# Regrouping the four activation transposes of the seven-product FFN step, with matching reordering on the scalar, vector and tensor engines

A Trainium2 kernel in raw Bass, reviewed for correctness before it was run.

## The reference

~~~python
import math
import jax, jax.numpy as jnp
from jax import lax
import numpy as np
D_MODEL = 1024
BATCH = 1
SEQ = 256
DEPTH = 2
POOL_WINDOWS = (2, 4, 8, 16)
N_POOL_GROUPS = 4
POOL_GROUP_DIM = 64
POOL_WIDTH = N_POOL_GROUPS * POOL_GROUP_DIM
DIFF_HEADS = 6
DIFF_HEAD_DIM = 64
DIFF_V_DIM = 2 * DIFF_HEAD_DIM
DIFF_QK = 2 * DIFF_HEADS * DIFF_HEAD_DIM
DIFF_WIDTH = DIFF_HEADS * DIFF_V_DIM
DIFF_QBLOCK = 128
CONV_CH = 256
CONV_WIDTH = 31
MOBA_HEADS = 6
MOBA_HEAD_DIM = 128
MOBA_WIDTH = MOBA_HEADS * MOBA_HEAD_DIM
MOBA_BLOCK = 256
MOBA_TOPK = 3
MOBA_QCHUNK = 16
MIX_WIDTH = POOL_WIDTH + DIFF_WIDTH
AB_IN = POOL_WIDTH + 2 * DIFF_QK + DIFF_WIDTH
CD_IN = 2 * CONV_CH + 3 * MOBA_WIDTH
D_FF = -(-8 * D_MODEL // (3 * 256)) * 256
N_AB = (DEPTH + 1) // 2
N_CD = DEPTH // 2
EPS = 1e-6
NEG = -1e30
kernel_name = "hybrid_pool_diffattn_conformer_moba_trunk"
def rms_norm(x, g):
    x32 = x.astype(jnp.float32)
    y = x32 * lax.rsqrt(jnp.mean(jnp.square(x32), axis=-1, keepdims=True) + EPS)
    return (y * g).astype(x.dtype)
def layer_norm(x, g, b):
    x32 = x.astype(jnp.float32)
    mu = jnp.mean(x32, axis=-1, keepdims=True)
    var = jnp.mean(jnp.square(x32 - mu), axis=-1, keepdims=True)
    return ((x32 - mu) * lax.rsqrt(var + EPS) * g + b).astype(x.dtype)
def multiscale_pool(u, w_groups, scale):
    B_, S, _ = u.shape
    u32 = u.astype(jnp.float32)
    cs = jnp.cumsum(u32, axis=1)
    cs = jnp.concatenate([jnp.zeros_like(cs[:, :1]), cs], axis=1)
    pos = jnp.arange(S)
    outs = []
    for g, w in enumerate(POOL_WINDOWS):
        sl = slice(g * POOL_GROUP_DIM, (g + 1) * POOL_GROUP_DIM)
        c = cs[:, :, sl]
        upper = c[:, 1:]
        lower = jnp.pad(c, ((0, 0), (w - 1, 0), (0, 0)))[:, :S]
        cnt = jnp.minimum(pos + 1, w).astype(jnp.float32)[None, :, None]
        outs.append((upper - lower) / cnt - u32[:, :, sl])
    d = jnp.stack(outs, axis=2).astype(u.dtype)
    y = jnp.einsum('bsgc,gcd->bsgd', d, w_groups)
    return y.reshape(B_, S, POOL_WIDTH) * scale
def diff_attention(q, k, v, lam_params, subln_g, lam_init):
    B_, S = q.shape[:2]
    lp = lam_params.astype(jnp.float32)
    lam = jnp.exp(jnp.sum(lp[0] * lp[1])) - jnp.exp(jnp.sum(lp[2] * lp[3])) + lam_init
    kh = k.transpose(0, 2, 1, 3)
    vh = v.transpose(0, 2, 1, 3)
    nblk = S // DIFF_QBLOCK
    qb = q.reshape(B_, nblk, DIFF_QBLOCK, 2 * DIFF_HEADS, DIFF_HEAD_DIM).transpose(1, 0, 3, 2, 4)
    key_pos = jnp.arange(S)
    scale = DIFF_HEAD_DIM ** -0.5
    def block(args):
        q_blk, bi = args
        s = jnp.einsum('bhqd,bhkd->bhqk', q_blk, kh).astype(jnp.float32) * scale
        q_pos = bi * DIFF_QBLOCK + jnp.arange(DIFF_QBLOCK)
        s = jnp.where(key_pos[None, :] <= q_pos[:, None], s, NEG)
        p = jax.nn.softmax(s, axis=-1).reshape(B_, DIFF_HEADS, 2, DIFF_QBLOCK, S)
        a = p[:, :, 0] - lam * p[:, :, 1]
        return jnp.einsum('bhqk,bhkd->bhqd', a.astype(vh.dtype), vh)
    o = lax.map(block, (qb, jnp.arange(nblk)))
    o = rms_norm(o, subln_g) * (1.0 - lam_init)
    return o.transpose(1, 0, 3, 2, 4).reshape(B_, S, DIFF_WIDTH)
def conformer_conv(u, conv_w, conv_b, ln_g, ln_b):
    h = u[..., :CONV_CH] * jax.nn.sigmoid(u[..., CONV_CH:])
    h = lax.conv_general_dilated(
        h, conv_w[:, None, :], window_strides=(1,), padding=[(CONV_WIDTH - 1, 0)],
        dimension_numbers=('NWC', 'WIO', 'NWC'), feature_group_count=CONV_CH) + conv_b
    return jax.nn.silu(layer_norm(h, ln_g, ln_b))
def moba_attention(q, k, v):
    B_, S = q.shape[:2]
    Sp = -(-S // MOBA_BLOCK) * MOBA_BLOCK
    pad = ((0, 0), (0, Sp - S), (0, 0), (0, 0))
    q, k, v = [jnp.pad(t, pad).transpose(0, 2, 1, 3) for t in (q, k, v)]
    nb = Sp // MOBA_BLOCK
    topk = min(MOBA_TOPK, nb)
    k_blocks = k.reshape(B_, MOBA_HEADS, nb, MOBA_BLOCK, MOBA_HEAD_DIM)
    v_blocks = v.reshape(B_, MOBA_HEADS, nb, MOBA_BLOCK, MOBA_HEAD_DIM)
    k_mean = jnp.mean(k_blocks.astype(jnp.float32), axis=3).astype(k.dtype)
    nch = Sp // MOBA_QCHUNK
    qc = q.reshape(B_, MOBA_HEADS, nch, MOBA_QCHUNK, MOBA_HEAD_DIM).transpose(2, 0, 1, 3, 4)
    b_idx = jnp.arange(B_)[:, None, None, None]
    h_idx = jnp.arange(MOBA_HEADS)[None, :, None, None]
    blk_ids = jnp.arange(nb)
    own_off = jnp.arange(MOBA_BLOCK)
    scale = MOBA_HEAD_DIM ** -0.5
    def chunk(args):
        q_c, ci = args
        start = ci * MOBA_QCHUNK
        i = start // MOBA_BLOCK
        q_pos = start + jnp.arange(MOBA_QCHUNK)
        gate = jnp.einsum('bhqd,bhnd->bhqn', q_c, k_mean).astype(jnp.float32)
        gate = jnp.where(blk_ids < i, gate, NEG)
        _, idx = lax.top_k(gate, topk)
        valid = idx < i
        k_sel = k_blocks[b_idx, h_idx, idx]
        v_sel = v_blocks[b_idx, h_idx, idx]
        s_sel = jnp.einsum('bhqd,bhqjkd->bhqjk', q_c, k_sel).astype(jnp.float32) * scale
        s_sel = jnp.where(valid[..., None], s_sel, NEG).reshape(B_, MOBA_HEADS, MOBA_QCHUNK, topk * MOBA_BLOCK)
        k_own = lax.dynamic_slice_in_dim(k, i * MOBA_BLOCK, MOBA_BLOCK, axis=2)
        v_own = lax.dynamic_slice_in_dim(v, i * MOBA_BLOCK, MOBA_BLOCK, axis=2)
        s_own = jnp.einsum('bhqd,bhkd->bhqk', q_c, k_own).astype(jnp.float32) * scale
        s_own = jnp.where(i * MOBA_BLOCK + own_off[None, :] <= q_pos[:, None], s_own, NEG)
        p = jax.nn.softmax(jnp.concatenate([s_sel, s_own], axis=-1), axis=-1)
        p_sel = p[..., :topk * MOBA_BLOCK].reshape(B_, MOBA_HEADS, MOBA_QCHUNK, topk, MOBA_BLOCK).astype(v.dtype)
        p_own = p[..., topk * MOBA_BLOCK:].astype(v.dtype)
        return (jnp.einsum('bhqjk,bhqjkd->bhqd', p_sel, v_sel)
                + jnp.einsum('bhqk,bhkd->bhqd', p_own, v_own))
    o = lax.map(chunk, (qc, jnp.arange(nch)))
    return o.transpose(1, 0, 3, 2, 4).reshape(B_, Sp, MOBA_WIDTH)[:, :S]
def setup_inputs(seed: int = 0) -> dict:
    key = jax.random.key(seed)
    ks = jax.random.split(key, 20)
    f32 = jnp.float32
    def nrm(k, shape, s):
        return jax.random.normal(k, shape, f32) * s
    return {
        "x": nrm(ks[0], (BATCH, SEQ, D_MODEL), 1.0),
        "norm_mix_g": 1.0 + nrm(ks[1], (DEPTH, D_MODEL), 0.02),
        "norm_ffn_g": 1.0 + nrm(ks[2], (DEPTH, D_MODEL), 0.02),
        "norm_final_g": 1.0 + nrm(ks[3], (D_MODEL,), 0.02),
        "ab_w_in": nrm(ks[4], (N_AB, D_MODEL, AB_IN), D_MODEL ** -0.5),
        "ab_w_out": nrm(ks[5], (N_AB, MIX_WIDTH, D_MODEL), MIX_WIDTH ** -0.5),
        "pool_w": nrm(ks[6], (N_AB, N_POOL_GROUPS, POOL_GROUP_DIM, POOL_GROUP_DIM), POOL_GROUP_DIM ** -0.5),
        "pool_scale": 1.0 + nrm(ks[7], (N_AB, POOL_WIDTH), 0.02),
        "diff_lambda": nrm(ks[8], (N_AB, 4, DIFF_HEAD_DIM), 0.1),
        "diff_subln_g": 1.0 + nrm(ks[9], (N_AB, DIFF_V_DIM), 0.02),
        "cd_w_in": nrm(ks[10], (N_CD, D_MODEL, CD_IN), D_MODEL ** -0.5),
        "cd_w_out": nrm(ks[11], (N_CD, MIX_WIDTH, D_MODEL), MIX_WIDTH ** -0.5),
        "conv_w": nrm(ks[12], (N_CD, CONV_WIDTH, CONV_CH), CONV_WIDTH ** -0.5),
        "conv_b": nrm(ks[13], (N_CD, CONV_CH), 0.02),
        "conv_ln_g": 1.0 + nrm(ks[14], (N_CD, CONV_CH), 0.02),
        "conv_ln_b": nrm(ks[15], (N_CD, CONV_CH), 0.02),
        "ffn_w_gate": nrm(ks[16], (DEPTH, D_MODEL, D_FF), D_MODEL ** -0.5),
        "ffn_w_up": nrm(ks[17], (DEPTH, D_MODEL, D_FF), D_MODEL ** -0.5),
        "ffn_w_down": nrm(ks[18], (DEPTH, D_FF, D_MODEL), D_FF ** -0.5),
    }
def reference(x, norm_mix_g, norm_ffn_g, norm_final_g, ab_w_in, ab_w_out, pool_w, pool_scale,
              diff_lambda, diff_subln_g, cd_w_in, cd_w_out, conv_w, conv_b, conv_ln_g, conv_ln_b,
              ffn_w_gate, ffn_w_up, ffn_w_down):
    B_, S, _ = x.shape
    h = x
    for layer in range(DEPTH):
        xn = rms_norm(h, norm_mix_g[layer])
        j = layer // 2
        if layer % 2 == 0:
            proj = xn @ ab_w_in[j]
            o = POOL_WIDTH
            u_pool = proj[..., :o]
            q = proj[..., o:o + DIFF_QK].reshape(B_, S, 2 * DIFF_HEADS, DIFF_HEAD_DIM)
            k = proj[..., o + DIFF_QK:o + 2 * DIFF_QK].reshape(B_, S, 2 * DIFF_HEADS, DIFF_HEAD_DIM)
            v = proj[..., o + 2 * DIFF_QK:].reshape(B_, S, DIFF_HEADS, DIFF_V_DIM)
            lam_init = 0.8 - 0.6 * math.exp(-0.3 * layer)
            y_a = multiscale_pool(u_pool, pool_w[j], pool_scale[j])
            y_b = diff_attention(q, k, v, diff_lambda[j], diff_subln_g[j], lam_init)
            mix = jnp.concatenate([y_a, y_b], axis=-1) @ ab_w_out[j]
        else:
            proj = xn @ cd_w_in[j]
            o = 2 * CONV_CH
            u_conv = proj[..., :o]
            q = proj[..., o:o + MOBA_WIDTH].reshape(B_, S, MOBA_HEADS, MOBA_HEAD_DIM)
            k = proj[..., o + MOBA_WIDTH:o + 2 * MOBA_WIDTH].reshape(B_, S, MOBA_HEADS, MOBA_HEAD_DIM)
            v = proj[..., o + 2 * MOBA_WIDTH:].reshape(B_, S, MOBA_HEADS, MOBA_HEAD_DIM)
            y_c = conformer_conv(u_conv, conv_w[j], conv_b[j], conv_ln_g[j], conv_ln_b[j])
            y_d = moba_attention(q, k, v)
            mix = jnp.concatenate([y_c, y_d], axis=-1) @ cd_w_out[j]
        h = h + mix
        hn = rms_norm(h, norm_ffn_g[layer])
        h = h + (jax.nn.silu(hn @ ffn_w_gate[layer]) * (hn @ ffn_w_up[layer])) @ ffn_w_down[layer]
    return rms_norm(h, norm_final_g)
_drawn_inputs = setup_inputs
def setup_inputs(seed=0):
    import zlib
    import numpy as np
    out = dict(_drawn_inputs(seed))
    spreads = {}
    factors = {'norm_ffn_g': 3.253,
     'norm_final_g': 3.013,
     'pool_scale': 7.182,
     'diff_subln_g': 3.933,
     'conv_b': 5.781,
     'conv_ln_g': 8.0,
     'conv_ln_b': 8.0}
    for name, (base, spread) in spreads.items():
        noise = np.random.default_rng([zlib.crc32(name.encode()), seed]).standard_normal(out[name].shape)
        drawn = base * np.exp(spread * noise) if base else spread * noise
        out[name] = __import__('jax').numpy.asarray(drawn.astype(out[name].dtype))
    for name, factor in factors.items():
        out[name] = (out[name] * factor).astype(out[name].dtype)
    return out
~~~

## The kernel before

This version passed the check below.

Parts that the change does not touch are left out, as marked.

~~~python
import math
from contextlib import ExitStack
import concourse.bass as bass
from concourse import mybir
F32 = mybir.dt.float32
F32R = mybir.dt.float32r
BF16 = mybir.dt.bfloat16
ALU = mybir.AluOpType
ACT = mybir.ActivationFunctionType
AX_X = mybir.AxisListType.X
P = 128
HALVES = 2
EPS = 1e-6
NEG = -1e30
POOL_WINDOWS = (2, 4, 8, 16)
LAM_INIT = 0.8 - 0.6 * math.exp(-0.3 * 0)
IDENT_MADE = 3
MASK_MADE = IDENT_MADE + 3
CONSTS_MADE = MASK_MADE + 1 + sum(1 + (w - 1) for w in POOL_WINDOWS)
CONV_SWISHED = 5
SLAB = 2048
PARTED = 4
FIRST_SLABS = 2
FIRST_PARTS = 3
RAW_SLOTS = 3
SLOTS = 6
LOADS = 2
OUT_ROWS = ((2, 0, 4, 6), (2, 4, 6, 0))
NAT = (4, 5)
NCH = 11
SEVEN_AT = ((4, 8), (4, 8))
SPARE = RAW_SLOTS
def before(l, i):
    return i - 2 if i - 2 in SEVEN_AT[l] else i - 1
def half_of_acts(l, i):
    return (i + sum(i - 2 >= a for a in SEVEN_AT[l])) % 2
def places():
# ... lines 38 to 93 left out
QK_BANKS = ((0, 1), (4, 5), (4, 5))
QK_PAIR_BANKS = (4, 5)
Q_FIRST = (0, 3)
R_BANK = 2
SCORE_BANKS = ((0, 1, 2), (0, 1, 2), (6, 4, 5))
PROB_T_BANKS = ((6, 7), (6, 2), (6, 4))
POOL_BANK = 1
OUT_BANK = (3, 7, 5)
Y_BANK = ((3, 7, 6), (3, 7, 7))
def trunk(nc, x, x_cols, norm_mix_g, norm_ffn_g, norm_final_g, params_in, slabs, out):
    SEQ, D = x.shape
    KC = D // P
    POOL = 256
    DFF = 2816
    TAPS = 31
    CONV = 256
    HEADS = 6
    HD = 128
    WIDTH = HEADS * HD
    HALFD = D // 2
# ... lines 114 to 118 left out
    SLABS = len(preps)
    assert slabs.shape[0] == len(loads) and params_in.shape[1] == 4 * P + 2 * (TAPS + 4)
    def unit_no(i, half):
        return 2 * half + i
    def up_slab(l, i):
        return place["up", l, i, 0]
    def down_slab(l, i):
        return place["down", l, i]
    def seven_no(l, i):
        return len(SEVEN_AT[0]) * l + SEVEN_AT[l].index(i)
    def ends_mixed(l, a):
        return l == 0 and a == NCH - 3
    def in_seven(l, i):
        return i in SEVEN_AT[l] or i - 1 in SEVEN_AT[l]
    ctx = ExitStack()
    with ctx:
        def sb(name, shape, dt=F32):
            return ctx.enter_context(nc.sbuf_tensor(name, shape, dt))
        def sem(name):
            return ctx.enter_context(nc.semaphore(name))
# ... lines 139 to 168 left out
        with ExitStack() as mixing:
            def mix_sb(name, shape):
                return mixing.enter_context(nc.sbuf_tensor(name, shape, F32))
# ... lines 172 to 182 left out
        bank = ctx.enter_context(nc.psum_tensor("bank", [P, 8, 512], F32))
# ... lines 184 to 207 left out
        UPAD = 16
# ... lines 209 to 216 left out
        PAD = TAPS - 1
# ... lines 218 to 291 left out
        pooled = sem("pooled")
        conv_step = sem("conv_step")
        up_done = sem("up_done")
        silu_done = sem("silu_done")
        act_ready = sem("act_ready")
        act_t = sem("act_t")
        summed = sem("summed")
        at_hi = sem("at_hi")
        at_lo = sem("at_lo")
        dve_chain = sem("dve_chain")
        POWS = ([("norm", 0, 0), ("norm", 0, 1)] + [("head", j, 0) for j in range(3)]
                + [("norm", st, hf) for st in (1, 2) for hf in range(2)]
                + [("ln", 0, 0)] + [("norm", st, hf) for st in (3, 4) for hf in range(2)])
        def pow_no(kind, a, b=0):
            return POWS.index((kind, a, b)) + 1
        def slot(s):
            return s % SLOTS
        def raw_of(r, c=slice(0, SLAB)):
            return spare[:, c] if r == SPARE else raw[:, r, c]
        def norm_no(st, half=0, b=0):
            return 4 * (st - 1) + 2 * half + b
        SUMS = ("t1", "t3", "t2", "t4")
        LOW_AT = [[i for i in range(2, NCH - l) if not in_seven(l, i)] for l in range(2)]
        SEVEN_HALF, SEVEN_CHUNK, SEVEN_TURN_BANK = (0, 1, 1, 0), (1, 1, 0, 0), (7, 4, 7, 6)
        LAST_TURN_BANK = (7, 7, 6, 7)
        EDGE = (0, 1)
        LAST_ACT = (2, half_of_acts(1, NCH - 1))
        TURNED = [2 * j + half for j in EDGE for half in range(HALVES)]
        def up_no(l, i):
            return (len(EDGE) + 2) * l + EDGE.index(i) + 1
        def last_up_no(q):
            return len(EDGE) + q + 1
        def turn_no(l, n):
            return len(TURNED) * l + 4 * (len(SEVEN_AT[0]) if l else 0) + TURNED.index(n) + 1
        def seven_turn_no(l, i, j):
            return len(TURNED) * (l + 1) + 4 * seven_no(l, i) + j + 1
        def turn_bank(l, a, j):
            return (LAST_TURN_BANK if ends_mixed(l, a) else SEVEN_TURN_BANK)[j]
        def sum_no(l, n):
            i, q = divmod(n, 2)
            return (2 * (NCH - len(EDGE)) - 4 * len(SEVEN_AT[0])) * l \
                + 2 * (i - len(EDGE) - 2 * sum(a < i for a in SEVEN_AT[l])) + q + 1
        def part_no(s, p=0):
            return FIRST_SLABS * p + s + 1 if s < FIRST_SLABS else FIRST_SLABS * (FIRST_PARTS - 1) + s + 1
        block = ctx.enter_context(nc.Block())
        @block.sync
        def _(sp):
            def load(n):
                key, r, free = loads[n]
                for what, count in free or ():
                    sp.wait_ge({"lo": lo_ready, "forms": forms_ready, "sum": block_sum}[what], count)
                for b in range(2):
                    c = slice(b * SLAB // 2, (b + 1) * SLAB // 2)
                    own = n < PARTED and b == 0
                    sp.dma_start(raw_of(r, c), slabs[n, :, c])\
                        .then_inc(half_loaded[n - FIRST_SLABS] if own else raw_loaded[r], 16)
# ... lines 348 to 365 left out
            def load_all(l, part):
                for n, (key, r, free) in enumerate(loads):
                    if key[1] == l and (key[0] if key[0] in ("mix", "out") else "ffn") == part:
                        if n == 0:
                            load_first()
# ... lines 371 to 429 left out
        def _(act):
            A = nc.scalar.activation
            def split_hi(s):
                r, made = preps[s]
                act.wait_ge(raw_loaded[r], made)
# ... lines 435 to 654 left out
            def ffn_act(l):
                U = 2 * NCH * l
                def silu(i, half, p):
                    if half == 0:
                        act.wait_ge(up_done, up_no(l, i))
                    else:
                        act.wait_ge(slab_used, up_slab(l, i) + 2)
                    A(tmp_t[:, p, :], bank[:, 4 + p, 0:256], ACT.Silu).then_inc(silu_done, 1)
                def at_hi_evac(n, p, ip, half):
# ... lines 664 to 687 left out
                def pair_low(i, q):
                    if l == 0 and i == NCH - 1:
                        act.wait_ge(up_done, last_up_no(q))
                    else:
                        act.wait_ge(slab_used, up_slab(l, i) + q + 1)
                    act.wait_ge(act_ready, U + 2 * i + q - 1)
                    b = 4 + 2 * q
# ... lines 695 to 702 left out
                def chunk(i, p):
                    s = up_slab(l, i) + 3
                    pair_low(i, 0)
                    split_hi(s)
                    gate_silu(2 * i, 0)
                    split_hi(s + 1)
                    if i == 2 and SEVEN_AT[l]:
                        forms_split()
                    act_hi(2 * i, 0, p)
                    pair_low(i, 1)
                    split_hi(s + 2)
                    gate_silu(2 * i + 1, 1)
                    act_hi(2 * i + 1, 1, p)
                def second_before_seven(i, p):
                    a = i + 2
                    pair_low(i, 0)
                    split_hi(up_slab(l, i + 1) + 1)
                    gate_silu(2 * i, 0)
                    split_hi(place["down", l, i])
                    act_hi(2 * i, 0, p)
                    if i == 2:
                        forms_split()
                    pair_low(i, 1)
                    split_hi(place["b11", l, a])
                    gate_silu(2 * i + 1, 1)
                    act_hi(2 * i + 1, 1, p)
# ... lines 729 to 741 left out
                    A(forms_hi[:, :, :, :], forms[:, :, :, :], ACT.Copy).then_inc(forms_hi_ready, 1)
                def seven_copy(a):
                    act.wait_ge(slab_used, place["b11", l, a] + 1)
                    act.wait_ge(act_ready, U + 2 * a - 1)
                    A(sum_a, bank[:, 4, :], ACT.Copy).then_inc(seven_copied, 1)
                def seven_silu(a, j):
                    act.wait_ge(seven_added, 7 * seven_no(l, a) + (4, 5, 6, 7)[j])
                    if j >= 2:
                        act.wait_ge(act_ready, U + 2 * a + j - 1)
                    A(seven_tmp[j % 2], seven_out[j][:, 0:256], ACT.Silu).then_inc(silu_done, 1)
                def seven_hi(a, j):
                    act.wait_ge(act_t, seven_turn_no(l, a, j))
                    half, ip = SEVEN_HALF[j], half_of_acts(l, a + SEVEN_CHUNK[j])
                    A(actT_hi[:, half, 2 * ip:2 * ip + 2, :].rearrange("p k t -> p (k t)"),
                      bank[:, turn_bank(l, a, j), 0:256], ACT.Copy).then_inc(at_hi, 1)
                def seven(a):
                    split_hi(place["down", l, a - 1])
                    seven_copy(a)
                    split_hi(place["b22", l, a])
                    split_hi(place["b21", l, a])
                    split_sum_hi(l, a, "t4")
                    seven_silu(a, 0)
                    split_hi(place["down", l, a + 1])
                    seven_silu(a, 1)
                    seven_hi(a, 0)
                    split_hi(up_slab(l, a + 2))
                    seven_silu(a, 2)
                    seven_hi(a, 1)
                    seven_silu(a, 3)
                    if ends_mixed(l, a):
                        split_hi(up_slab(l, a + 2) + 1)
                        seven_hi(a, 2)
                    else:
                        seven_hi(a, 2)
                        split_hi(up_slab(l, a + 2) + 1)
                    seven_hi(a, 3)
                    split_hi(place["down", l, a])
                for i in range(2, NCH - 1):
                    if i + 1 in SEVEN_AT[l]:
                        chunk_before_seven(i, half_of_acts(l, i))
                    elif i + 2 in SEVEN_AT[l]:
                        if i == 2 or in_seven(l, i - 1):
                            split_hi(up_slab(l, i + 1))
                        second_before_seven(i, half_of_acts(l, i))
                    elif i in SEVEN_AT[l]:
                        seven(i)
                    elif not in_seven(l, i):
                        chunk(i, half_of_acts(l, i))
                        if i + 3 in SEVEN_AT[l]:
                            split_hi(up_slab(l, i + 2))
                last = NCH - 1
                nxt, st = place["end", l], 2 * l + 2
                if l == 0:
                    pair_low(last, 0)
                split_his(nxt - 1)
                gate_silu(2 * last, 0)
                act_hi(2 * last, 0, LAST_ACT[l])
                if l == 0:
                    pair_low(last, 1)
                gate_silu(2 * last + 1, 1)
# ... lines 802 to 835 left out
        def _(dve):
            V = nc.vector
# ... lines 838 to 863 left out
            def cols_los(*ks):
                for k in ks:
                    if k == 0:
                        dve.wait_ge(cols_loaded[0], 16)
                        V.tensor_scalar(xT_hi[:, :, 0, :], x_in[0].rearrange("p (n t) -> p n t", n=HALVES), gcol[:, 0:1],
                                        None, ALU.mult).then_inc(col0_hi, 1)
                        dve.wait_ge(col0_hi, 1)
                    else:
# ... lines 872 to 887 left out
            def norm_add(st, half):
                for b in range(2):
# ... lines 890 to 895 left out
                    if st == 4:
                        dve.wait_ge(gain_loaded, 16 * st)
                        dve.wait_ge(h_added, 4 * (st - 1) + 2 * half + b + 1)
                        V.tensor_tensor(gained[:, b, :], hp, gain[:, b * HALFD:(b + 1) * HALFD],
                                        ALU.mult).then_inc(gain_used, 1)
            def norm_scale(st, half, meanwhile=None):
                n = 4 * st + 2 * half
                dve.wait_ge(squared, n + 1)
# ... lines 904 to 924 left out
            def last_columns():
# ... lines 926 to 929 left out
                dve.wait_ge(squared, 19)
                V.tensor_scalar(meansq[:, 1:2], sumsq[:, 2:3], EPS, None, ALU.add).then_inc(dve_chain, 1)
                chain[0] += 1
                dve.wait_ge(edge_done, 1)
# ... lines 934 to 1124 left out
            def mix1_dve():
# ... lines 1126 to 1181 left out
                link(last)
                V.tensor_scalar(meansq[:, 2:4], mv[:, :, 1], EPS, None, ALU.add).then_inc(pow_asked, 1)
                normalize(2)
                y_lo_evac(1, 1)
# ... lines 1186 to 1210 left out
            def ffn_dve(l):
                U = 2 * NCH * l
# ... lines 1213 to 1216 left out
                def at_lo_evac(n, np_, ip, half):
                    dve.wait_ge(at_hi, U + n + 1)
                    hi = actT_hi[:, half, 2 * ip:2 * ip + 2, :].rearrange("p k t -> p (k t)")
                    lo = actT_lo[:, half, 2 * ip:2 * ip + 2, :].rearrange("p k t -> p (k t)")
                    V.tensor_tensor(lo, bank[:, 6 + np_, 0:256], hi.bitcast(F32), ALU.subtract).then_inc(at_lo, 1)
                def make_forms():
                    n = KC // 2
# ... lines 1224 to 1264 left out
                def pair_sum(i, q):
                    b = 4 + 2 * q
                    if l == 1 and i == NCH - 1:
                        dve.wait_ge(slab_used, up_slab(l, i) + q + 1)
                        V.reduce_sum(gate_up[:, q, :, :], bank[:, b:b + 2, :].rearrange("p m (s t) -> p m t s", s=2),
                                     AX_X).then_inc(summed, 1)
# ... lines 1271 to 1278 left out
                def act_lo(n, q, ip):
                    dve.wait_ge(at_hi, U + n + 1)
                    V.tensor_tensor(actT_lo[:, :, 2 * ip + q, :], act_sb[:, q, :].rearrange("p (h t) -> p h t", h=HALVES),
                                    actT_hi[:, :, 2 * ip + q, :].bitcast(F32), ALU.subtract).then_inc(at_lo, 1)
                def chunk(i, p):
                    s = up_slab(l, i) + 3
                    pair_sum(i, 0)
                    split_lo(s)
                    swiglu(2 * i, 0)
                    split_lo(s + 1)
                    act_lo(2 * i, 0, p)
                    if i == 2 and SEVEN_AT[l]:
                        split_forms()
                    pair_sum(i, 1)
# ... lines 1293 to 1309 left out
                def second_before_seven(i, p):
                    a = i + 2
                    pair_sum(i, 0)
                    split_lo(up_slab(l, i + 1) + 1)
                    swiglu(2 * i, 0)
                    split_lo(down_slab(l, i))
                    act_lo(2 * i, 0, p)
                    if i == 2:
# ... lines 1318 to 1336 left out
                def seven_add(a, m):
                    name, b, o, i = (("t2", 6, sum_d, sum_a), ("t1", 5, sum_b, sum_d), ("t3", 7, sum_d, sum_d),
                                     ("t1", 5, sum_c, sum_d), ("b22", 4, sum_b, sum_b), ("b21", 5, sum_a, sum_a),
                                     ("t4", 6, sum_d, sum_d))[m]
                    if m == 0:
                        dve.wait_ge(seven_copied, seven_no(l, a) + 1)
                    if m in (1, 3):
                        dve.wait_ge(seven_added, 7 * seven_no(l, a) + m)
                    dve.wait_ge(slab_used, place[name, l, a] + 1)
                    V.tensor_tensor(o, bank[:, b, :], i, ALU.add).then_inc(seven_added, 1)
                def seven_gate(a, j):
                    n = U + 2 * a + j + 1
                    both = seven_out[j]
                    dve.wait_ge(silu_done, n)
                    V.tensor_tensor(both[:, 0:256], seven_tmp[j % 2], both[:, 256:512], ALU.mult).then_inc(act_ready, 1)
                def seven_act_lo(a, j):
                    dve.wait_ge(at_hi, U + 2 * a + j + 1)
                    half, ip = SEVEN_HALF[j], half_of_acts(l, a + SEVEN_CHUNK[j])
                    hi, lo = (t[:, half, 2 * ip:2 * ip + 2, :].rearrange("p k t -> p (k t)") for t in (actT_hi, actT_lo))
                    V.tensor_tensor(lo, bank[:, turn_bank(l, a, j), 0:256], hi.bitcast(F32),
                                    ALU.subtract).then_inc(at_lo, 1)
                def seven(a):
                    split_lo(down_slab(l, a - 1))
                    seven_lo(a, "b22")
                    block_add(a, 3)
                    seven_lo(a, "b21")
                    seven_add(a, 0)
                    seven_add(a, 1)
                    seven_add(a, 2)
                    seven_add(a, 3)
                    seven_lo(a, "t4")
                    seven_gate(a, 0)
                    seven_add(a, 4)
                    split_lo(down_slab(l, a + 1))
                    seven_act_lo(a, 0)
                    seven_gate(a, 1)
                    seven_add(a, 5)
                    if ends_mixed(l, a):
                        split_lo(up_slab(l, a + 2))
                        seven_add(a, 6)
                        seven_act_lo(a, 1)
                        seven_gate(a, 2)
                        seven_gate(a, 3)
                        split_lo(up_slab(l, a + 2) + 1)
                        seven_act_lo(a, 2)
                        seven_act_lo(a, 3)
                        return
                    seven_add(a, 6)
                    seven_act_lo(a, 1)
                    seven_gate(a, 2)
                    seven_gate(a, 3)
                    split_lo(up_slab(l, a + 2))
                    seven_act_lo(a, 2)
                    split_lo(up_slab(l, a + 2) + 1)
                    seven_act_lo(a, 3)
                    split_lo(down_slab(l, a))
                for i in range(2, NCH - 1):
                    if i + 1 in SEVEN_AT[l]:
                        chunk_before_seven(i, half_of_acts(l, i))
                    elif i + 2 in SEVEN_AT[l]:
                        if i == 2 or in_seven(l, i - 1):
                            split_lo(up_slab(l, i + 1))
                        second_before_seven(i, half_of_acts(l, i))
                    elif i in SEVEN_AT[l]:
                        seven(i)
                    elif not in_seven(l, i):
                        chunk(i, half_of_acts(l, i))
                        if i + 3 in SEVEN_AT[l]:
                            split_lo(up_slab(l, i + 2))
                last = NCH - 1
                nxt, st = place["end", l], 2 * l + 2
                if l == 0:
                    if ends_mixed(l, before(l, last)):
                        split_lo(down_slab(l, before(l, last)))
                    pair_sum(last, 0)
                    split_lo_half(nxt - 1, 0)
                    swiglu(2 * last, 0)
                    split_lo_half(nxt - 1, 1)
                else:
# ... lines 1416 to 1453 left out
        def _(pe):
            T = nc.tensor
# ... lines 1456 to 1462 left out
            def w_part(s, c0, n):
                return w_hi[:, slot(s), c0:c0 + n], w_lo[:, slot(s), c0:c0 + n]
            def unit(s, static, half, b, width=512, slabs=2, release=False, done=None, st=None,
                     midway=None):
                per = KC // slabs
                for k in range(KC):
                    if k == KC // 2 and midway:
                        midway()
                    if st is not None and k % 4 == 0:
                        pe.wait_ge(xt_lo, norm_no(st, half, k // 4) + 1)
                    if k % per == 0:
                        pe.wait_ge(lo_ready, s + k // per + 1)
                    hi, lo = w_part(static + k // per, (k % per) * width, width)
                    last = split_product(bank[:, b, 0:width], xT_hi[:, half, k, :], xT_lo[:, half, k, :],
                                         hi, lo, k == 0, k == KC - 1)
                    if release and k % per == per - 1:
                        last.then_inc(slab_used, 1)
                if not release:
                    last.then_inc(done, 1)
            def first_units():
                def split_done(parted, done, t, k):
                    if t < FIRST_SLABS and k % 4 < FIRST_PARTS:
                        pe.wait_ge(parted, part_no(t, k % 4))
                    elif k % 4 == 0:
# ... lines 1487 to 1617 left out
            def turn_probs(l, j):
                step = 2 if l == 0 else 1
                pe.wait_ge(probs_ready, 3 * l + j + 1)
                for hd in range(2):
# ... lines 1622 to 1625 left out
                    last.then_inc(prob_t, 1)
            def attend(l, j, between=None):
                turn_probs(l, j)
                if between:
# ... lines 1630 to 1649 left out
            def y_transposes(j):
# ... lines 1651 to 1653 left out
                last.then_inc(y_t, 1)
            def rows_product(s, static, half, b, act_hi, act_lo, first, last_slab, slabs=1, release=None):
                pe.wait_ge(lo_ready, s + 1)
                for k in range(2):
# ... lines 1658 to 1714 left out
            def mix(l):
# ... lines 1716 to 1757 left out
                else:
# ... lines 1759 to 1777 left out
                    out_slab(l, 0, 1)
                    attend(l, 2, lambda: out_slab(l, 1, 0, (0,)))
                    out_slab(l, 1, 0, (1,))
                    layer_norm_transposes()
# ... lines 1782 to 1790 left out
            def ffn(l):
                U, f, e = 2 * NCH * l, ffn0[l], NCH - 1
                def up(i, half, n, static, st=None, midway=None):
                    if n >= 2:
                        pe.wait_ge(act_ready, U + n - 1)
                    unit(up_slab(l, i), static, half, 4 + i,
                         release=half == 1, done=up_done, st=st, midway=midway)
                def transposes(n, p):
                    pe.wait_ge(act_ready, U + n + 1)
                    if n >= 2:
                        pe.wait_ge(at_lo, U + n - 1)
                    for k in range(2):
                        last = T.transpose(bank[:, 6 + p, k * P:(k + 1) * P], tmp_a[:, p, k * P:(k + 1) * P],
                                           ident[:, :])
                    last.then_inc(act_t, 1)
                def down(i, n, static, half, ip, first=False, final=False, between=None, blocks=(0, 1), slabs=1, release=None):
                    pe.wait_ge(at_lo, U + n + 1)
                    for b in blocks:
                        rows_product(down_slab(l, i), static, half, b, actT_hi[:, half, 2 * ip:2 * ip + 2, :],
                                     actT_lo[:, half, 2 * ip:2 * ip + 2, :], first, final, slabs, release)
                        if b == 0 and between:
                            between()
                st = 2 * l + 1
                up(0, 0, 0, f, st=st)
                def second_half_transposes():
                    pe.wait_ge(x_kept, 2 * l + 2)
                    norm_transposes(st, 1)
                up(1, 0, 1, f + 2, midway=second_half_transposes)
                pe.wait_ge(xt_lo, norm_no(st) + 3)
                transposes(0, 0)
# ... lines 1821 to 1823 left out
                transposes(2, 0)
                down(0, 0, f + 4, 0, 0, first=True)
                down(0, 2, f + 4, 1, 0, first=True)
                transposes(3, 1)
                def pair(s, static, b, done=None, between=None):
                    pe.wait_ge(lo_ready, s + 1)
                    for m in range(2):
                        if m and between:
                            between()
                        for k in range(KC):
                            hi, _ = w_part(static, 2 * k * P + m * P, P)
                            T.matmul(bank[:, b + m, :], hi, xT[:, k, :, :, :], start=k == 0, stop=False)
                        for k in range(KC):
                            _, lo = w_part(static, 2 * k * P + m * P, P)
                            last = T.matmul(bank[:, b + m, 0:SEQ], lo, xT_hi[:, :, k, :], start=False, stop=k == KC - 1)
                    last.then_inc(done or slab_used, 1)
                def chunk(i, halves=(0, 1)):
                    s, d = up_slab(l, i), before(l, i)
                    paired = i - 1 not in EDGE and not in_seven(l, i - 1)
                    if paired:
                        pe.wait_ge(summed, sum_no(l, 2 * i - 2))
                    else:
                        pe.wait_ge(act_ready, U + 2 * i - 1)
                    pair(s, s, 4)
                    if paired:
                        pe.wait_ge(summed, sum_no(l, 2 * i - 1))
                    else:
                        pe.wait_ge(at_lo, U + 2 * i)
                    pair(s + 1, s + 1, 6)
                    for half in halves:
                        down(d, 2 * i - 1, down_slab(l, d), half, half_of_acts(l, d))
                def product(name, a, b, hi, lo):
                    s, n = place[name, l, a], KC // 2
                    pe.wait_ge(lo_ready, s + 1)
                    for k in range(n):
                        w1, w2 = w_part(s, k * 512, 512)
                        last = split_product(bank[:, b, :], hi[:, k, :], lo[:, k, :], w1, w2, k == 0, k == n - 1)
                    last.then_inc(slab_used, 1)
                def seven(a):
                    b, c = a + 1, 7 * seven_no(l, a)
                    n = KC // 2
                    (a11, a12), (_, a22) = (tuple((xT_hi[:, h, k:k + n, :], xT_lo[:, h, k:k + n, :]) for k in (0, n))
                                            for h in (1, 0))
                    (s2, s4), (s3, s1) = (tuple((forms_hi[:, h, k:k + n, :], forms_lo[:, h, k:k + n, :]) for k in (0, n))
                                          for h in (1, 0))
                    def turn(j):
                        pe.wait_ge(act_ready, U + 2 * a + j + 1)
                        if ends_mixed(l, a) and j == 3:
                            pe.wait_ge(at_lo, U + 2 * a + 2)
                        for k in range(2):
                            last = T.transpose(bank[:, turn_bank(l, a, j), k * P:(k + 1) * P],
                                               seven_out[j][:, k * P:(k + 1) * P], ident[:, :])
                        last.then_inc(act_t, 1)
                    pe.wait_ge(summed, sum_no(l, 2 * a - 2))
                    product("b11", a, 4, *a11)
                    pe.wait_ge(forms_ready, l + 1)
                    product("t1", a, 5, *s1)
                    pe.wait_ge(summed, sum_no(l, 2 * a - 1))
                    product("t3", a, 7, *s3)
                    product("t2", a, 6, *s2)
                    for half in range(HALVES):
                        down(a - 1, 2 * a - 1, down_slab(l, a - 1), half, half_of_acts(l, a - 1))
                    pe.wait_ge(seven_copied, seven_no(l, a) + 1)
                    product("b22", a, 4, *s4)
                    pe.wait_ge(seven_added, c + 4)
                    product("b21", a, 5, *a12)
                    turn(0)
                    product("t4", a, 6, *a22)
                    down(b, 2 * a, down_slab(l, b), 0, half_of_acts(l, b), between=lambda: turn(1))
                    if ends_mixed(l, a):
                        def last_turns():
                            turn(2)
                            turn(3)
                        pe.wait_ge(seven_added, c + 6)
                        pair(up_slab(l, e), up_slab(l, e), 4, up_done, last_turns)
                    else:
                        down(b, 2 * a + 1, down_slab(l, b), 1, half_of_acts(l, b), between=lambda: turn(2))
                        turn(3)
                for i in range(2, e):
                    if i in SEVEN_AT[l]:
                        seven(i)
                    elif not in_seven(l, i):
                        chunk(i, (0,) if l == 0 and i == e - 1 else (0, 1))
                def final_by_tiles(half):
                    a_hi, a_lo = (t[:, half, 2 * LAST_ACT[l]:2 * LAST_ACT[l] + 2, :] for t in (actT_hi, actT_lo))
                    pe.wait_ge(lo_ready, down_slab(l, e) + 1)
                    for k in range(2):
                        pe.wait_ge(at_lo, U + 2 * e + 1 + k)
                        for b in range(2):
                            hi, lo = w_part(down_slab(l, e), k * D + b * HALFD, HALFD)
                            last = split_product(bank[:, 2 * half + b, :], a_hi[:, k, :], a_lo[:, k, :], hi, lo,
                                                 False, k == 1)
                            if k == 1:
                                last.then_inc(acc_done, 1)
                d, used = before(l, e), up_done if l == 0 else slab_used
                if not ends_mixed(l, d):
                    pe.wait_ge(act_ready, U + 2 * e - 1)
                    pair(up_slab(l, e), up_slab(l, e), 4, used)
                pe.wait_ge(at_lo, U + 2 * e)
                pair(up_slab(l, e) + 1, up_slab(l, e) + 1, 6, used)
                down(d, 2 * e - 1, down_slab(l, d), 0, half_of_acts(l, d))
                final_by_tiles(0)
                if l == 0:
                    c = e - 1 if ends_mixed(l, d) else e - 2
                    down(c, 2 * e - 1, down_slab(l, c), 1, half_of_acts(l, c), slabs=3)
                    down(d, 2 * e - 1, down_slab(l, d), 1, half_of_acts(l, d))
                    norm_transposes(st + 1, 0, (0,))
                    down(e, 2 * e + 1, down_slab(l, e), 1, LAST_ACT[l], final=True,
                         between=lambda: norm_transposes(st + 1, 0, (1,)))
                else:
                    down(d, 2 * e - 1, down_slab(l, d), 1, half_of_acts(l, d), blocks=(0,))
                    down(e, 2 * e + 1, down_slab(l, e), 1, LAST_ACT[l], final=True, blocks=(0,))
                    down(d, 2 * e - 1, down_slab(l, d), 1, half_of_acts(l, d), blocks=(1,))
                    a_hi, a_lo = (t[:, 1, 2 * LAST_ACT[l]:2 * LAST_ACT[l] + 2, :] for t in (actT_hi, actT_lo))
                    for c in (0, 256):
                        for k in range(2):
                            hi, lo = w_part(down_slab(l, e), k * D + HALFD + c, 256)
                            o = bank[:, 4, 0:256] if c else bank[:, 3, 0:256]
                            last = split_product(o, a_hi[:, k, :], a_lo[:, k, :], hi, lo, c > 0 and k == 0, k == 1)
                        last.then_inc(slab_used if c else edge_done, 1)
            pe.wait_ge(ones_made, 1)
# ... lines 1945 to 1948 left out
_INS = ["x", "x_cols", "norm_mix_g", "norm_ffn_g", "norm_final_g", "params_in", "slabs"]
def kernel(**inputs):
# ... lines 1951 to 1961 left out
    channel = _np.concatenate(
        [a["conv_w"][0].T] + [a[k][0][:, None] for k in ("conv_b", "conv_ln_g", "conv_ln_b", "pool_scale")], axis=1)
    a["params_in"] = _np.concatenate(
        [a["pool_w"].reshape(2, 2, 64, 64).transpose(1, 2, 0, 3).reshape(128, 128),
         _np.tile(a["diff_subln_g"].reshape(1, 128), (128, 1)), _np.tile(a["diff_lambda"].reshape(1, 256), (128, 1)),
# ... lines 1967 to 1973 left out
    for l in range(2):
# ... lines 1975 to 1984 left out
        slabs += [rows(w_out, 128 * k0) for k0 in OUT_ROWS[l]]
        gate, up, down = (a[k][l] for k in ("ffn_w_gate", "ffn_w_up", "ffn_w_down"))
        def block(i, j):
            return columns(4 * j, 4, (gate, 256 * i, 256), (up, 256 * i, 256))
        for key, _, _ in places()[0]:
            if key[0] == "up" and key[1] == l:
                i, n = key[2:]
                slabs.append(block(i, n) if i < 2 else
                             columns(0, 8, (gate, 256 * i + 128 * n, 128), (up, 256 * i + 128 * n, 128)))
            elif key[0] == "block" and key[1] == l:
                slabs.append(block(*key[2:]))
            elif key[0] == "down" and key[1] == l:
                slabs.append(rows(down, 256 * key[2]))
    a["slabs"] = _np.stack(slabs)
    nc = _bacc.Bacc("TRN2", target_bir_lowering=False, num_devices=1)
    arrays, args = {}, []
    for name in _INS:
        t = _np.ascontiguousarray(a[name])
        arrays[f"in_{name}"] = t
        args.append(nc.dram_tensor(f"in_{name}", t.shape, _mybir.dt.from_np(t.dtype), kind="ExternalInput").ap())
    args.append(nc.dram_tensor("out", a["x"].shape, _mybir.dt.float32, kind="ExternalOutput").ap())
# ... lines 2006 to 2009 left out
~~~

## The change

The seven-product step of the FFN turns four gated tiles through the tensor engine, and these transposes were spread over several products. The change gathers them in two pairs: turns 0 and 1 inside product `t4` after its first k step, and turns 2 and 3 between the two blocks of a `down` or inside the last `pair`. The scalar and vector engines take their SiLU, gate, high-part and low-part work in a matching order. The last mixed step moves turn 1 to bank 4, so that neither turn of a pair waits for the other's bank.

~~~diff
--- before.py
+++ after.py
@@ -312,9 +312,9 @@
             return 4 * (st - 1) + 2 * half + b
         SUMS = ("t1", "t3", "t2", "t4")
         LOW_AT = [[i for i in range(2, NCH - l) if not in_seven(l, i)] for l in range(2)]
         SEVEN_HALF, SEVEN_CHUNK, SEVEN_TURN_BANK = (0, 1, 1, 0), (1, 1, 0, 0), (7, 4, 7, 6)
-        LAST_TURN_BANK = (7, 7, 6, 7)
+        LAST_TURN_BANK = (7, 4, 6, 7)
         EDGE = (0, 1)
         LAST_ACT = (2, half_of_acts(1, NCH - 1))
         TURNED = [2 * j + half for j in EDGE for half in range(HALVES)]
         def up_no(l, i):
@@ -762,19 +762,19 @@
                     split_sum_hi(l, a, "t4")
                     seven_silu(a, 0)
                     split_hi(place["down", l, a + 1])
                     seven_silu(a, 1)
+                    split_hi(up_slab(l, a + 2))
                     seven_hi(a, 0)
-                    split_hi(up_slab(l, a + 2))
+                    seven_hi(a, 1)
                     seven_silu(a, 2)
-                    seven_hi(a, 1)
-                    seven_silu(a, 3)
                     if ends_mixed(l, a):
                         split_hi(up_slab(l, a + 2) + 1)
-                        seven_hi(a, 2)
+                        seven_silu(a, 3)
                     else:
-                        seven_hi(a, 2)
+                        seven_silu(a, 3)
                         split_hi(up_slab(l, a + 2) + 1)
+                    seven_hi(a, 2)
                     seven_hi(a, 3)
                     split_hi(place["down", l, a])
                 for i in range(2, NCH - 1):
                     if i + 1 in SEVEN_AT[l]:
@@ -1364,32 +1364,31 @@
                     seven_add(a, 1)
                     seven_add(a, 2)
                     seven_add(a, 3)
                     seven_lo(a, "t4")
+                    seven_gate(a, 1)
                     seven_gate(a, 0)
                     seven_add(a, 4)
                     split_lo(down_slab(l, a + 1))
                     seven_act_lo(a, 0)
-                    seven_gate(a, 1)
+                    seven_act_lo(a, 1)
                     seven_add(a, 5)
                     if ends_mixed(l, a):
                         split_lo(up_slab(l, a + 2))
                         seven_add(a, 6)
-                        seven_act_lo(a, 1)
                         seven_gate(a, 2)
                         seven_gate(a, 3)
                         split_lo(up_slab(l, a + 2) + 1)
                         seven_act_lo(a, 2)
                         seven_act_lo(a, 3)
                         return
                     seven_add(a, 6)
-                    seven_act_lo(a, 1)
                     seven_gate(a, 2)
                     seven_gate(a, 3)
                     split_lo(up_slab(l, a + 2))
                     seven_act_lo(a, 2)
+                    seven_act_lo(a, 3)
                     split_lo(up_slab(l, a + 2) + 1)
-                    seven_act_lo(a, 3)
                     split_lo(down_slab(l, a))
                 for i in range(2, NCH - 1):
                     if i + 1 in SEVEN_AT[l]:
                         chunk_before_seven(i, half_of_acts(l, i))
@@ -1851,12 +1850,14 @@
                         pe.wait_ge(at_lo, U + 2 * i)
                     pair(s + 1, s + 1, 6)
                     for half in halves:
                         down(d, 2 * i - 1, down_slab(l, d), half, half_of_acts(l, d))
-                def product(name, a, b, hi, lo):
+                def product(name, a, b, hi, lo, midway=None):
                     s, n = place[name, l, a], KC // 2
                     pe.wait_ge(lo_ready, s + 1)
                     for k in range(n):
+                        if k == 1 and midway:
+                            midway()
                         w1, w2 = w_part(s, k * 512, 512)
                         last = split_product(bank[:, b, :], hi[:, k, :], lo[:, k, :], w1, w2, k == 0, k == n - 1)
                     last.then_inc(slab_used, 1)
                 def seven(a):
@@ -1867,10 +1868,8 @@
                     (s2, s4), (s3, s1) = (tuple((forms_hi[:, h, k:k + n, :], forms_lo[:, h, k:k + n, :]) for k in (0, n))
                                           for h in (1, 0))
                     def turn(j):
                         pe.wait_ge(act_ready, U + 2 * a + j + 1)
-                        if ends_mixed(l, a) and j == 3:
-                            pe.wait_ge(at_lo, U + 2 * a + 2)
                         for k in range(2):
                             last = T.transpose(bank[:, turn_bank(l, a, j), k * P:(k + 1) * P],
                                                seven_out[j][:, k * P:(k + 1) * P], ident[:, :])
                         last.then_inc(act_t, 1)
@@ -1886,20 +1885,22 @@
                     pe.wait_ge(seven_copied, seven_no(l, a) + 1)
                     product("b22", a, 4, *s4)
                     pe.wait_ge(seven_added, c + 4)
                     product("b21", a, 5, *a12)
-                    turn(0)
-                    product("t4", a, 6, *a22)
-                    down(b, 2 * a, down_slab(l, b), 0, half_of_acts(l, b), between=lambda: turn(1))
+                    def first_turns():
+                        turn(0)
+                        turn(1)
+                    def last_turns():
+                        turn(2)
+                        turn(3)
+                    product("t4", a, 6, *a22, midway=first_turns)
+                    down(b, 2 * a, down_slab(l, b), 0, half_of_acts(l, b))
                     if ends_mixed(l, a):
-                        def last_turns():
-                            turn(2)
-                            turn(3)
+                        pe.wait_ge(at_lo, U + 2 * a + 2)
                         pe.wait_ge(seven_added, c + 6)
                         pair(up_slab(l, e), up_slab(l, e), 4, up_done, last_turns)
                     else:
-                        down(b, 2 * a + 1, down_slab(l, b), 1, half_of_acts(l, b), between=lambda: turn(2))
-                        turn(3)
+                        down(b, 2 * a + 1, down_slab(l, b), 1, half_of_acts(l, b), between=last_turns)
                 for i in range(2, e):
                     if i in SEVEN_AT[l]:
                         seven(i)
                     elif not in_seven(l, i):
~~~

## The check

The check is the build for the chip, then a run in the instruction-level simulator with its race detector on. The run must end, and the outputs must be finite and agree with the reference within bounds. The ways it can end:

A. it passes
B. a data race: two accesses to the same memory (SBUF, PSUM or DRAM) that nothing orders, a PSUM bank conflict among them
C. a semaphore race: a wait that different increments can meet, or an increment or clear that is not ordered with a wait and can change what the wait sees
D. deadlock or hang: instructions wait on each other for ever, whether the build finds the cycle, the simulator stops, or the run times out
E. NaN or inf turns up in an output or on the way
F. wrong values: finite, but they differ from the reference by more than the check allows
G. a read of memory that was never written or still holds another tile's data, or an access out of bounds
H. the build refuses the kernel: no space, an operand or instruction that the hardware rules do not allow, or a check of the builder such as low-precision accumulation
I. the chip stops the program with an error

## The review, before the run

The riskiest part is the new order inside each engine's queue, because the engines wait on one another's counts.

**DVE against ACT, gates 0 and 1.** This is the place that deserves the least trust. The new DVE order is `seven_add(a, 0..3)`, `seven_lo(a, "t4")`, `seven_gate(a, 1)`, `seven_gate(a, 0)`, `seven_add(a, 4)`.

`seven_gate(a, j)` begins with `dve.wait_ge(silu_done, n)`, where n = U + 2a + j + 1. Take the first trip, l = 0, a = 4, U = 0, `seven_no` = 0. Chunks 0 to 3 leave `silu_done` at 8, so gate 1 needs 10, which means `seven_silu(4, 1)` must have finished.

That SiLU begins with `act.wait_ge(seven_added, 7 * seven_no(l, a) + (4, 5, 6, 7)[j])`, which is 5 for j = 1. Each `seven_add` gives one increment, and seven per step match the factor 7. Before gate 1, DVE has issued only m = 0 to 3, so `seven_added` is 4. The fifth increment is `seven_add(a, 4)`, behind the blocked gate in the same in-order queue.

DVE therefore waits for ACT and ACT waits for a later DVE instruction. `seven_silu(4, 0)` passes at 4 and brings `silu_done` to 9, which is one short. PE also stops: `turn(0)` inside `t4` waits for `act_ready` ≥ 9, but the count stays at 8. No other visible increment can break the cycle. The old order had gate 0, then add 4, then gate 1, and did not have this cycle.

**The meaning of `act_ready`.** Swapping the gates also breaks the count. `turn(0)` waits for U+2a+1, which would now mean that gate 1 is done, while it reads `seven_out[0]`, written by gate 0. That would be an unordered read, but execution cannot reach it.

**Checked and sound apart from that:**
- Bank 7, turn 0: `t3` is read by add 2, and PE has passed `seven_added` ≥ c+4 before `b21`.
- Bank 4, turn 1: add 4 must have read `b22`. The count U+2a+2 requires both gates, and gate 1 needs SiLU 1, hence add 4.
- Bank 4 reuse in the mixed step: the new `pe.wait_ge(at_lo, U + 2 * a + 2)` covers the reads by `seven_hi(a, 1)` and `seven_act_lo(a, 1)` before `pair` writes.
- Bank 7 for a later turn: `down(b, 2 * a, ...)` or the mixed wait covers `seven_act_lo(a, 0)`.
- Bank 6 for a later turn: gates 2 and 3 follow `seven_add(a, 6)`, which reads `t4`.
- Bank 6, start of `t4`: add 0 has read `t2`, covered by c+4. The turns between k = 0 and k = 1 write banks 7 and 4, so they do not clear the accumulation bits of bank 6.
- `seven_tmp` reuse: `seven_silu(a, 2)` follows `seven_hi(a, 1)`, which follows turn 1 and thus both gates. `seven_silu(a, 3)` comes later on ACT.
- High and low parts: DVE now takes low parts 0 and 1 before add 5. ACT makes both high parts before SiLU 2, which needs add 5. This closes no cycle.
- `at_hi`, `at_lo` and `act_t` still get four increments per step in order of j.
- Shapes, dtypes and numerics do not change, and nothing visible gives the build an illegal operand.

Slot waits inside `split_hi` and `split_lo` are not shown. ACT moves `split_hi(up_slab(l, a + 2))` earlier, so those waits remain a smaller doubt. They cannot rescue the cycle above.

Chances: A 2%, B 2%, C 1%, D 93%, E 0.5%, F 0.5%, G 0.5%, H 0.5%, I 0%.

Forecast: D.

## The result

The version deadlocked.

~~~text
DeadlockException: Deadlock detected!
simulate(): machine quiescent with 51 timeline(s) still parked — deadlock:
  core 0 I-167: parked on SemWait { wait: SyncWait { sync_type: semaphore, id: 137, ant_name: Some("lo_ready"), wait_mode: sem_ge_imm, wait_value: Some(35), wait_reg: None }, receive_overhead_ns: 0 }
  core 0 I-1740: parked on SemWait { wait: SyncWait { sync_type: semaphore, id: 188, ant_name: Some("silu_done"), wait_mode: sem_ge_imm, wait_value: Some(10), wait_reg: None }, receive_overhead_ns: 7 }
  core 0 I-1742: parked on DeviceAcquire { device: Engine { engine: DVE, component: WAIT_STAGE }, role: OTHER, parts: DeviceParts { mask: 65535, mode: 0 } }
  core 0 I-1744: parked on DeviceAcquire { device: Engine { engine: DVE, component: WAIT_STAGE }, role: OTHER, parts: DeviceParts { mask: 65535, mode: 0 } }
  core 0 I-1746: parked on DeviceAcquire { device: Engine { engine: DVE, component: WAIT_STAGE }, role: OTHER, parts: DeviceParts { mask: 65535, mode: 0 } }
  core 0 I-1748: parked on DeviceAcquire { device: Engine { engine: DVE, component: WAIT_STAGE }, role: OTHER, parts: DeviceParts { mask: 65535, mode: 0 } }
  core 0 I-1750: parked on DeviceAcquire { device: Engine { engine: DVE, component: WAIT_STAGE }, role: OTHER, parts: DeviceParts { mask: 65535, mode: 0 } }
  core 0 I-1752: parked on DeviceAcquire { device: Engine { engine: DVE, component: WAIT_STAGE }, role: OTHER, parts: DeviceParts { mask: 65535, mode: 0 } }
  core 0 I-1754: parked on DeviceAcquire { device: Engine { engine: DVE, component: WAIT_STAGE }, role: OTHER, parts: DeviceParts { mask: 65535, mode: 0 } }
  core 0 I-1756: parked on DeviceAcquire { device: Engine { engine: DVE, component: WAIT_STAGE }, role: OTHER, parts: DeviceParts { mask: 65535, mode: 0 } }
  core 0 I-1764: parked on DeviceAcquire { device: Engine { engine: DVE, component: ISSUE_QUEUE }, role: OTHER, parts: DeviceParts { mask: 65535, mode: 0 } }
  core 0 I-3684: parked on DeviceAcquire { device: Engine { engine: PE, component: WAIT_STAGE }, role: OTHER, parts: DeviceParts { mask: 65535, mode: 0 } }
  core 0 I-3684: parked on SemWait { wait: SyncWait { sync_type: semaphore, id: 189, ant_name: Some("act_ready"), wait_mode: sem_ge_imm, wait_value: Some(9), wait_reg: None }, receive_overhead_ns: 29 }
  core 0 I-3685: parked on DeviceAcquire { device: Engine { engine: PE, component: WAIT_STAGE }, role: OTHER, parts: DeviceParts { mask: 65535, mode: 0 } }
  core 0 I-3687: parked on DeviceAcquire { device: Engine { engine: PE, component: WAI
~~~

## The repair

A later version passed the same check. Against the failing version:

~~~diff
--- before.py
+++ after.py
@@ -1359,21 +1359,21 @@
                     split_lo(down_slab(l, a - 1))
                     seven_lo(a, "b22")
                     block_add(a, 3)
                     seven_lo(a, "b21")
                     seven_add(a, 0)
                     seven_add(a, 1)
                     seven_add(a, 2)
                     seven_add(a, 3)
                     seven_lo(a, "t4")
-                    seven_gate(a, 1)
                     seven_gate(a, 0)
                     seven_add(a, 4)
+                    seven_gate(a, 1)
                     split_lo(down_slab(l, a + 1))
                     seven_act_lo(a, 0)
                     seven_act_lo(a, 1)
                     seven_add(a, 5)
                     if ends_mixed(l, a):
                         split_lo(up_slab(l, a + 2))
                         seven_add(a, 6)
                         seven_gate(a, 2)
                         seven_gate(a, 3)
~~~

## Why

The fault is the place of one line in the DVE part of `seven`. The failing order is `seven_add(a, 3)`, `seven_lo(a, "t4")`, `seven_gate(a, 1)`, `seven_gate(a, 0)`, `seven_add(a, 4)`.

On DVE the waiter comes before the holder. `seven_gate(a, 1)` begins with `dve.wait_ge(silu_done, n)`, where n = U + 2a + 2. `seven_add(a, 4)` stands two lines later and ends in `.then_inc(seven_added, 1)`.

On ACT the order is `seven_silu(a, 0)`, `split_hi(place["down", l, a + 1])`, `seven_silu(a, 1)`. `seven_silu(a, 1)` waits for `7 * seven_no(l, a) + (4, 5, 6, 7)[j]` with j = 1, and gives the increment of `silu_done` that gate 1 needs. So gate 1 waits for SiLU 1, and SiLU 1 waits for add 4, which is queued on DVE behind gate 1.

With numbers for l = 0, a = 4: U = 0 and `seven_no` = 0. Adds 0 to 3 bring `seven_added` to 4. SiLU 0 passes at 4, and SiLU 1 needs 5. Gate 1 needs `silu_done` at 10.

The message agrees:
- I-1740 is parked on `silu_done` with value 10, which is 2·4 + 1 + 1.
- The instructions listed after it on DVE are parked on the engine's `WAIT_STAGE` or `ISSUE_QUEUE`.
- I-3684 on PE is parked on `act_ready` with value 9. That is `turn(0)`, whose wait is U + 2a + 1.

PE passed `pe.wait_ge(seven_added, c + 4)` on the way to `turn(0)`, so `seven_added` had reached 4. `act_ready` could not reach 9, because gate 0 also stands behind gate 1 on DVE.

The wait in SiLU 1 appears to guard data. Add 4 is the `b22` row of the table, which adds bank 4 into `sum_b`. The order of adds and SiLU thresholds indicates that SiLU 1 reads that sum, though the definition of `seven_out` is left out. Lowering the threshold would therefore be no cure.

The repair moves `seven_gate(a, 1)` to just after `seven_add(a, 4)`. Add 4 needs only `b22` from PE, which PE issues before `t4`. Then `seven_added` reaches 5, SiLU 1 brings `silu_done` to 10, and gate 1 passes.

The same move restores the count. Gate 0 again gives the ninth `act_ready` and gate 1 the tenth, so `turn(0)` at 9 means that gate 0 has written `seven_out[0]`. This is a cure: it removes the cycle without weakening any wait.

Swapping only the two gates, to gate 0, gate 1, add 4, would leave the cycle (not run). Moving add 4 to the front and keeping gate 1 before gate 0 would break the cycle, but then 9 would mean that gate 1 had finished while `turn(0)` reads the output of gate 0 (not run).

The rest of the change stays in the version that passed and is not the cause. That covers the turns grouped through `midway` and `last_turns`, bank 4 in `LAST_TURN_BANK`, the moved `at_lo` wait and the new ACT order.

The printed message breaks off, so ACT's own wait on `seven_added` is not seen. I-167, parked on `lo_ready` at 35, fits a load held up by the stalled DVE, but the evidence does not settle where it belongs.

## On a chip

Yes, a chip would very likely hang here too: the cycle lies in the semaphore counts and the order of the code, and the Trainium skill's "PSUM — Partial Sum Buffer" says the ScalarE and VectorE queues are strict FIFO, so add 4 cannot overtake gate 1. "Debugging Trainium Hangs" lists an unsatisfiable set of semaphore waits as a cause of kernel hangs; this kernel was not run on a chip.

## The review in hindsight

The review was right in both letter and place. The deciding step was to put numbers on both sides at l = 0, a = 4: gate 1 needs `silu_done` at 10, SiLU 1 needs `seven_added` at 5, and "The fifth increment is `seven_add(a, 4)`, behind the blocked gate in the same in-order queue." The tool reported the same two visible waits, `silu_done` at 10 and `act_ready` at 9.

It also saw that swapping the gates changes what a count of `act_ready` means. That tells why the repair puts gate 0 first again as well as moving gate 1 behind add 4. Its smaller doubt, the earlier `split_hi(up_slab(l, a + 2))`, came to nothing: that line stays in the version that passed.

## What to carry to other kernels

When instructions are reordered within an engine's queue, write down for each moved wait which increment meets it and what that increment's own engine waits for. If the chain returns to an instruction that now stands later in the same queue, and no other increment can meet a wait on the chain, the kernel deadlocks. When several instructions increment one counter and readers take a given value to mean a given instruction, keep their order, or the count stands for other data.
